# A change to a kernel

A Trainium2 kernel in raw Bass. Each change is traced through the code before it is run; then its result is given, and at the end why.

## The inputs

From the reference program:

~~~python
D_MODEL = 1024
BATCH = 1
SEQ = 256
DEPTH = 1
HEAD_DIM = 64
SCALE = HEAD_DIM ** -0.5
EPS = 1e-6
NEG = -1e30
DIL_PAIRS = ((128, 1), (512, 4), (2048, 16))
N_DIL_GROUPS = len(DIL_PAIRS)
HEADS_A = 8
WIDTH_A = N_DIL_GROUPS * HEADS_A * HEAD_DIM
OUT_A = HEADS_A * HEAD_DIM
ROT_DIM_A = HEAD_DIM // 4
THETA_PARTIAL = 500000.0
HEADS_B_Q = 8
HEADS_B_KV = 2
WIDTH_B_Q = HEADS_B_Q * HEAD_DIM
WIDTH_B_KV = HEADS_B_KV * HEAD_DIM
OUT_B = WIDTH_B_Q
Q_BLOCK = 128
GRID_W = 64
THETA_AXIAL = 10000.0
N_BRANCHES = 2
IN_COLS = 3 * WIDTH_A + WIDTH_B_Q + 2 * WIDTH_B_KV + N_BRANCHES * D_MODEL
N_EXPERTS = 32
TOP_K = 4
D_FF = 1024
SWIGLU_LIMIT = 7.0
SWIGLU_ALPHA = 1.702
EXPERT_BLOCK = 128
DEPTH_2 = 2
N_MIXERS = 3
GDN_DK = 128
GDN_DV = 128
GDN_HEADS = D_MODEL // GDN_DK
GDN_CONV = 4
GDN_CHUNK = 64
GDN_QK = GDN_HEADS * GDN_DK
GDN_V = GDN_HEADS * GDN_DV
GDN_IN = 2 * GDN_QK + 2 * GDN_V + 2 * GDN_HEADS
MOBA_DH = 128
MOBA_HEADS = D_MODEL // MOBA_DH
MOBA_BLOCK = 256
def setup_inputs(seed=0):
    out = dict(first_inputs(seed))
    for name, value in second_inputs(seed + 1).items():
        if name != "x":
            out[name + "_2"] = value
    return out
def setup_inputs(seed=0):
    import zlib
    import numpy as np
    out = dict(_drawn_inputs(seed))
    spreads = {}
    factors = {'qn_a': 3.053,
     'kn_a': 5.092,
     'qn_b': 3.459,
     'b_gate_up': 4.705,
     'b_down': 5.343,
     'a_norm_g_2': 22.807}
    for name, (base, spread) in spreads.items():
        noise = np.random.default_rng([zlib.crc32(name.encode()), seed]).standard_normal(out[name].shape)
        drawn = base * np.exp(spread * noise) if base else spread * noise
        out[name] = jnp.asarray(drawn.astype(out[name].dtype))
    for name, factor in factors.items():
        out[name] = (out[name] * factor).astype(out[name].dtype)
    return out
~~~

## The kernel

This version passes the check below. Parts that the changes do not touch are left out, as marked.

~~~python
from contextlib import ExitStack
import numpy as np
import concourse.bass as bass
from concourse import mybir
F32 = mybir.dt.float32
F32R = mybir.dt.float32r
I32 = mybir.dt.int32
U32 = mybir.dt.uint32
ALU = mybir.AluOpType
ACT = mybir.ActivationFunctionType
AX = mybir.AxisListType.X
P = 128
S = 256
NT = S // P
D = 1024
# ... lines 16 to 23 left out
MAXBLK = S * TOPK // BLK + NE
# ... lines 25 to 31 left out
def shape_constants():
# ... lines 33 to 37 left out
    pos = np.arange(S, dtype=np.float32)
# ... lines 39 to 43 left out
    cos_a = np.concatenate([c, c, np.ones((S, 48))], 1)
    sin_a = np.concatenate([-s, s], 1)
    cr, sr = angles((np.arange(S) // 64).astype(np.float32), 16, 10000.0)
    cc, sc = angles((np.arange(S) % 64).astype(np.float32), 16, 10000.0)
# ... lines 48 to 59 left out
    q, k = np.arange(S)[:, None], np.arange(S)[None, :]
# ... lines 61 to 92 left out
W_CHUNKS = ([("q_b", 0, 4608, 512), ("kv_b", 0, 5120, 256)] +
# ... lines 94 to 96 left out
            [("gate", j, 5376 + 512 * j, 512) for j in range(4)])
# ... lines 98 to 105 left out
                events.append(("half", c, tile, half))
# ... lines 107 to 154 left out
TURN_GDN = 16
# ... lines 156 to 222 left out
            events.append(("half", c, tile, 0))
# ... lines 224 to 230 left out
            events.append(("half", c, tile, 1))
# ... lines 232 to 246 left out
def program(nc, t, out):
    ctx = ExitStack()
    with ctx:
# ... lines 250 to 254 left out
        late = sb("late", [P, NT * NG * S])
        res = sb("res", [P, NT, D])
        with ExitStack() as low_scope:
            pre_low = low_scope.enter_context(nc.sbuf_tensor("pre_low", [P, KD, S], F32R))
# ... lines 259 to 267 left out
        with ExitStack() as first_scope:
# ... lines 269 to 271 left out
            with ExitStack() as high_scope:
                pre_high = high_scope.enter_context(nc.sbuf_tensor("pre_high", [P, KD, S], F32R))
            actT = sb1("actT", [P, KD, S])
            with ExitStack() as o_scope:
                o_scope.enter_context(nc.sbuf_tensor("ahead_of_o", [P, 3072], F32))
                oT_parts = o_scope.enter_context(nc.sbuf_tensor("oT_parts", [P, 2, 2, 4, S], F32R))
# ... lines 278 to 280 left out
        act_parts = sb("act_parts", [P, 2, KD, S], F32R)
        hid_parts = sb("hid_parts", [P, 2, 22, S], F32R)
        sb("arena_rest", [P, 17920 - 13312])
        ps = ctx.enter_context(nc.psum_tensor("ps", [P, 8, 512], F32))
# ... lines 285 to 310 left out
        qT_a, kT_a = area(0, 12, S), area(3072, 12, S)
        v_a = area(6144, NT, 1536)
        qT_b, kT_b, v_b = area(9216, 4, S), area(10240, S), area(10496, NT, P)
# ... lines 314 to 327 left out
        xT = area(6144, KD, S)
# ... lines 329 to 357 left out
        v_step, a_step, p_step = sem("vector_step"), sem("scalar_step"), sem("pool_step")
# ... lines 359 to 400 left out
        (late_in, ba_in, ln_in, silu_done, gd_logits, gd_soft, gd_g, gd_gc, gd_cols, gd_decay,
         un_turned, un_squared, un_summed, un_scale, un_ready, un_back, un_evac, v_turned, v_scaled,
         gd_pair, gd_diff, gd_e, gd_lt, iv_ct, iv_t1, iv_t1s, iv_y, iv_x, fin_pe, fin_dve, fin_act,
         o_squared, o_summed, o_scale, o_gated, ln_mean, ln_square, ln_scale, ln_done,
# ... lines 405 to 423 left out
        qT, kT = area(0, H2, S), area(2048, H2, S)
        vT = ring[:, 5, 0:H2 * S].rearrange("p (h n) -> p h n", n=S)
        aT = area(4096, 4, 512)
        vb = area(6144, 4, 512)
        k_dec, k_beta = area(8192, 2, 512), area(9216, 2, 512)
        o_gdn = area(8192, NT, D)
# ... lines 430 to 433 left out
        conv = area(10240, 2, S)
# ... lines 435 to 437 left out
        U0, w1T = area(2048, 2, 512), area(3072, 2, 512)
        state, U1 = area(10240, 2, 512), area(11264, 2, 512)
# ... lines 440 to 457 left out
        qT_m, kT_m, v_m = area(2048, H2, S), area(4096, H2, S), area(6144, NT, D)
        o_m = area(8192, NT, D)
        heads_m, swap_m = area(10240, 2, 512), area(11264, P)
        probs_m, probsT_m = area(11392, 2, S), area(11904, S)
# ... lines 462 to 628 left out
        def _(pe):
# ... lines 630 to 666 left out
            def scores(u):
                if u < PAIR_UNITS:
# ... lines 669 to 672 left out
                    for kv in range(2):
                        q = slice(64 * kv, 64 * kv + 64)
                        mm = pe.matmul(ps[:, 4 + kv, 0:S], qT_b[q, pair, tile * P:(tile + 1) * P],
                                       kT_b[q, :], start=True, stop=True)
                else:
# ... lines 678 to 682 left out
                    for g in range(NG):
                        mm = pe.matmul(ps[:, 4 + g // 2, (g % 2) * S:(g % 2 + 1) * S],
# ... lines 685 to 693 left out
            def weighted(u):
                pe.wait_ge(pt_act, u + 1)
                pe.wait_ge(probs_ready, min(u + 2, UNITS))
                if u < PAIR_UNITS:
                    pe.wait_ge(v_ready, 2)
                    for kv in range(2):
                        for kt in range(2):
                            j = 2 * kv + kt
                            mm = pe.matmul(ps[:, 5, S + 64 * kv:S + 64 * kv + 64],
# ... lines 703 to 705 left out
                else:
# ... lines 707 to 711 left out
                    for j in range(6):
                        g, kt = divmod(j, 2)
                        mm = pe.matmul(ps[:, 5, S:S + 64], probsT[:, j * P:(j + 1) * P],
# ... lines 715 to 939 left out
            for kind, n in GDN_TIMELINE:
                if kind == "conv":
# ... lines 942 to 944 left out
                    for k in range(KD):
                        at = P * (n % 4)
                        mm = pe.matmul(ps[:, g % GB, 0:S], raw_place(load, KD, 512)[:, k, at:at + P],
# ... lines 948 to 965 left out
                elif kind == "unit_turn":
# ... lines 967 to 970 left out
                    src = (qT, kT)[which]
# ... lines 972 to 978 left out
                else:
# ... lines 980 to 988 left out
                    elif kind == "pair":
# ... lines 990 to 995 left out
                        for j in range(4):
# ... lines 997 to 1002 left out
                            mm = pe.matmul(ps[:, 7, c], kT[:, h, s], qT[:, h, s], start=True,
                                           stop=True)
                        mm.then_inc(gd_pair, 1)
                    elif kind == "left_turn":
                        pe.wait_ge(iv_x, FIRST_XT[n])
                        if n == 0:
                            pe.wait_ge(v_scaled, 4)
                        else:
                            pe.wait_ge(iv_x, FIRST_X[n - 1])
                        for j, at in eighths:
                            mm = pe.matmul(ps[at, 3, j], XT_64[at, n, j], ident[at, at], start=True,
                                           stop=True)
                        mm.then_inc(iv_y, 1)
            for z in range(2, 4):
                read_out(pe, G_Z + z)
            def left_product(n):
                group, b = n % 4, 4 * (n % 2)
                if n < 20:
                    pe.wait_ge(iv_ct, n + 1)
                pe.wait_ge(iv_x, 8 + n - 3 if n > 3 else FIRST_X[n])
                if n >= 2:
                    pe.wait_ge(iv_t1s, n - 1)
                if n < 20:
                    for j, at in eighths:
                        mm = pe.matmul(ps[at, b, j], level_ct[at, n % 2, j], X_64[at, group, j],
                                       start=True, stop=True)
                else:
                    for j in range(4):
                        c = slice(64 * j, 64 * j + 64)
                        mm = pe.matmul(ps[64:P, b, c], LT[0:64, group, j * P + 64:(j + 1) * P],
                                       X_64[0:64, group, c], start=True, stop=True)
                mm.then_inc(iv_t1, 1)
            def both_products(n):
                group, b = n % 4, 4 * (n % 2)
                pe.wait_ge(iv_t1s, n + 1)
                if n >= 2:
                    pe.wait_ge(iv_x, 8 + n - 1)
                if n < 20:
                    for j, at in eighths:
                        pe.matmul(ps[at, b + 1, j], XT_64[at, group, j], left[at, n % 2, j],
                                  start=True, stop=True)
                    for j, at in eighths:
                        mm = pe.matmul(ps[at, b + 2, j], left[at, n % 2, j], XT_64[at, group, j],
                                       start=True, stop=True)
                else:
                    for j in range(4):
                        c = slice(64 * j, 64 * j + 64)
                        mm = pe.matmul(ps[0:64, b + 2, c], left[64:P, n % 2, c],
                                       XT_64[64:P, group, c], start=True, stop=True)
                mm.then_inc(iv_y, 1)
            for n in range(24 + 2):
                if n < 24:
                    left_product(n)
                if n >= 2:
                    both_products(n - 2)
            def batch(bank, lhs, rhs, wait):
                for s_, v_ in wait:
                    pe.wait_ge(s_, v_)
                for j in range(4):
                    c = slice(j * P, (j + 1) * P)
                    mm = pe.matmul(ps[:, bank, c], lhs(c), rhs(c), start=True, stop=True)
                mm.then_inc(fin_pe, 1)
            for half in range(2):
                batch(half, lambda c: XT[:, half, c], lambda c: vb[:, half, c],
                      [(iv_x, 8 + 24), (iv_ct, 24)])
# ... lines 1068 to 1091 stand in the diff
            def mixer_out(g, load, first, layer, between):
                for tile in range(NT):
                    for n in range(2):
                        at = None
                        if (tile, n) == (0, 1) and between:
                            at = (KD // 2, between)
# ... lines 1098 to 1104 stand in the diff
                    j, tile = divmod(i, 2)
                    read_out(pe, up_product(layer, j, tile))
                    if layer + i:
                        pe.wait_ge(hid_split, 12 * layer + i)
                    for c in range(FFN_CHUNKS[j] // P):
                        mm = pe.transpose(ps[:, 3, c * P:(c + 1) * P],
                                          hidden[:, i % 2, c * P:(c + 1) * P], ident)
                    mm.then_inc(hid_turned, 1)
                g = G_FFN[layer]
                for tile in range(NT):
                    for part_ in range(2):
                        second(g + 2 * tile + part_, tok(tile), LOAD_FFN[layer] + part_, KD, 512,
                               (TURN_LN1[layer], tile),
                               (2, lambda: turn_normed(4 * layer + 1))
                               if (tile, part_) == (0, 1) else None)
                g += 4
                for j, n in list(enumerate(FFN_CHUNKS))[1:]:
                    for part_ in range(2):
                        for tile in range(NT):
                            second(g, tok(tile), LOAD_FFN[layer] + 2 * j + part_, KD, n)
                            g += 1
                            if part_ == 0:
                                turn_hidden(2 * j - 2 + tile)
                def w2_piece(n, piece, tile):
                    k0, k1 = W2_PARTS[piece]
                    load = LOAD_FFN[layer] + 12 + 3 * n + piece
                    i = g + 2 * n + tile
                    if piece == 0:
                        pe.wait_ge(gemm_free[i % GB], i // GB)
                    s_ = slice(tile * P, (tile + 1) * P)
                    kn = k1 - k0
                    for k in range(kn):
                        split_wait(load, k, kn)
                        mm = exact(ps[:, i % GB, :],
                                   (hid_high[:, k0 + k, s_], hid_low[:, k0 + k, s_]),
                                   [part_place(load, a, kn, 512)[:, k, :] for a in range(2)],
                                   start=(k0 + k == 0), stop=(k0 + k == 21))
                    if piece == 2:
                        mm.then_inc(gemm_ready, 1)
                    elif tile:
                        mm.then_inc(w2_used, 1)
                for piece in range(3):
                    if piece == 2:
                        turn_hidden(10)
                        turn_hidden(11)
                    pe.wait_ge(hid_split, 12 * layer + 4 * (piece + 1))
                    for tile in range(NT):
                        w2_piece(0, piece, tile)
                for tile in range(NT):
                    w2_piece(1, 0, tile)
                for tile in range(NT):
                    w2_piece(1, 1, tile)
                    if layer == 0 and tile:
                        pe.wait_ge(ln_done, 3)
                        turn(6, 0, res)
                    w2_piece(1, 2, tile)
            feed_forward(0)
            m = 0
            for event in MOBA_TIMELINE:
                if event[0] == "half":
                    _, c, tile, half = event
                    g = G_MOBA + 2 * c + tile
                    load = LOAD_MOBA + c
# ... lines 1168 to 1224 left out
        def _(act):
# ... lines 1226 to 1235 left out
            for tile in range(NT):
                for b in range(2):
                    s_ = (slice(None), slice(4 * b, 4 * b + 4), slice(tile * P, (tile + 1) * P))
                    act.wait_ge(turn_done, 2 * tile + b + 1)
                    act.activation(pre_high[s_], xT[s_], ACT.Copy).then_inc(act_high_done, 1)
            def cast_quarter(load, q):
# ... lines 1242 to 1253 left out
                act.activation(part_place(load, 0, kn, n)[:, s_, :],
                               slot(raw_slot(load), kn, n)[:, s_, :], ACT.Copy).then_inc(pre_cast, 1)
            m = 0
            e = 0
            for event in TIMELINE:
# ... lines 1259 to 1261 left out
                if event[0] == "half" and event[3] == 1:
# ... lines 1263 to 1270 left out
                    if kind == "kv_b":
                        act.activation(v_b[:, tile, :], ps[:, bank, P:2 * P], ACT.Copy)\
# ... lines 1273 to 1282 left out
                    elif kind == "v_a":
                        act.activation(v_a[:, tile, group * 512:(group + 1) * 512], ps[:, bank, :],
                                       ACT.Copy).then_inc(gemm_free[bank], 1)
# ... lines 1286 to 1293 left out
                elif event[0] == "turn_heads":
# ... lines 1295 to 1304 left out
                    act.activation(dst, src, ACT.Copy).then_inc(heads_evac, 1)
                    e += 1
                elif event[0] == "attend":
                    i = event[1]
                    if 0 <= i - 1 < UNITS:
                        act.wait_ge(probs_turned, i)
                        act.activation(probsT[:, 0:512], ps[:, 6, :], ACT.Copy).then_inc(pt_act, 1)
                    if i < UNITS:
# ... lines 1313 to 1315 left out
                        if i < PAIR_UNITS:
                            for kv in range(2):
                                ins = act.activation(probs[:, kv * S:(kv + 1) * S],
                                                     ps[:, 4 + kv, 0:S], ACT.Exp,
# ... lines 1320 to 1325 left out
            for b in range(2):
                for tile in range(NT):
                    act.wait_ge(o_turned, 2 * b + tile + 1)
                    act.activation(oT_parts[:, 0, b, :, tile * P:(tile + 1) * P],
                                   ps[:, 4 + 2 * b + tile, :].rearrange("p (c s) -> p c s", s=P),
                                   ACT.Copy).then_inc(act_high_done, 1)
# ... lines 1332 to 1351 left out
            for tile in range(NT):
                for b in range(2):
                    act.wait_ge(turned, 4 + 2 * tile + b + 1)
                    act.activation(pre_high[:, 4 * b:4 * b + 4, tile * P:(tile + 1) * P],
                                   ps[:, 4 + 2 * tile + b, :].rearrange("p (k n) -> p k n", n=P),
                                   ACT.Copy).then_inc(act_high_done, 1)
# ... lines 1358 to 1373 left out
            act.activation(gate_sumT.rearrange("p a b -> p (a b)"), ps[:, 3, 0:2 * P], ACT.Copy)\
# ... lines 1375 to 1378 left out
            with act.Fori(0, blocks) as b:
# ... lines 1380 to 1382 left out
                act.activation(weightsT.rearrange("p a b -> p (a b)"), ps[:, 1, 0:2 * P], ACT.Copy)\
                    .then_inc(m_gtsb, 1)
                act.wait_ge(used[5], b + 1)
                act.activation(y_e, ps[:, 3, :], ACT.Copy).then_inc(m_y, 1)
            for tile in range(NT):
                for b in range(2):
                    act.wait_ge(turned, TURN_X2 + 2 * tile + b + 1)
                    act.activation(actT[:, 4 * b:4 * b + 4, tile * P:(tile + 1) * P],
                                   ps[:, 4 + 2 * tile + b, :].rearrange("p (k n) -> p k n", n=P),
                                   ACT.Copy).then_inc(turn_done, 1)
            act.wait_ge(gd_logits, 1)
            step.on(act.activation(beta, ba[:, :, 0:8], ACT.Sigmoid))
            step.on(act.activation(e_alog, a_log, ACT.Exp))
            n = step.on(act.activation(nab[:, :, 0:8], nab[:, :, 0:8], ACT.Exp))
            act.wait_ge(a_step, n)
            act.activation(lsp[:, :, 0:8], nab[:, :, 0:8], ACT.Ln, bias=ones_col).then_inc(gd_soft, 1)
            for kind, n in GDN_TIMELINE:
                if kind == "conv":
                    read_out(act, G_QKV + n)
                    act.activation((qT, kT, vT)[n // 8][:, n % 8, :], conv[:, n % 2, :], ACT.Silu)\
                        .then_inc(silu_done, 1)
                elif kind == "z":
                    g = G_Z + n
                    act.wait_ge(gemm_ready, g + 1)
                    act.activation(z_rows[:, n % 2, (n // 2) * 512:(n // 2) * 512 + 512],
                                   ps[:, g % GB, :], ACT.Silu).then_inc(gemm_free[g % GB], 1)
                elif kind == "sums":
                    act.wait_ge(gd_cols, 1)
                    step.on(act.activation(e_cum, cum, ACT.Exp))
                    act.activation(k_scale, rest, ACT.Exp).then_inc(gd_decay, 1)
                elif kind == "unit_turn":
                    act.wait_ge(un_turned, n + 1)
                    if n:
                        act.wait_ge(un_summed, n)
                    act.activation(unit_sq, ps[:, 4 + n % 2, :], ACT.Square).then_inc(un_squared, 1)
                elif kind == "unit_back":
                    which, half, tile = n // 4, (n // 2) % 2, n % 2
                    act.wait_ge(un_back, n + 1)
                    act.activation((qT, kT)[which][:, 4 * half:4 * half + 4, tile * P:(tile + 1) * P],
                                   ps[:, 6 + n % 2, :].rearrange("p (j n) -> p j n", n=P), ACT.Copy)\
                        .then_inc(un_evac, 1)
                elif kind == "pair":
                    act.wait_ge(gd_diff, n + 1)
                    act.activation(decay[:, n % 2], decay[:, n % 2], ACT.Exp).then_inc(gd_e, 1)
            def cast_part(load, q):
                k, n = LOAD_SHAPES[load]
                if q == 0:
                    act.wait_ge(loaded2[load % len(RAW_SLOTS)], 16 * (load // len(RAW_SLOTS) + 1))
                    if load >= LOAD_GDN_OUT + 2:
                        used_up(act, load - 2)
                w = k // parts_of(load)
                s_ = slice(w * q, w * q + w)
                act.activation(part_place(load, 0, k, n)[:, s_, :], raw_place(load, k, n)[:, s_, :],
                               ACT.Copy).then_inc(pre_cast, 1)
            def cast_load(load):
                for q in range(parts_of(load)):
                    cast_part(load, q)
            def turn_high(first, tile):
                for b in range(2):
                    act.wait_ge(turned, first + 2 * tile + b + 1)
                    act.activation(act_high[:, 4 * b:4 * b + 4, tile * P:(tile + 1) * P],
                                   ps[:, 4 + 2 * tile + b, :].rearrange("p (k n) -> p k n", n=P),
                                   ACT.Copy).then_inc(act_high_done, 1)
            for n in range(24):
                act.wait_ge(iv_t1, n + 1)
                if n >= 2:
                    act.wait_ge(iv_y, 4 + n - 1)
                rows_64 = slice(0 if n < 20 else 64, P)
                act.activation(left[rows_64, n % 2], ps[rows_64, 4 * (n % 2), 0:256], ACT.Copy)\
                    .then_inc(iv_t1s, 1)
                if n in GDN_SPLITS:
                    cast_part(*GDN_SPLITS[n])
            for i, dst in enumerate((U0[:, 0], U0[:, 1], w1T[:, 0], w1T[:, 1])):
                act.wait_ge(fin_pe, i + 1)
# ... lines 1457 to 1469 stand in the diff
            def ln_squares(i):
                act.wait_ge(ln_mean, i + 1)
                if i % 2:
                    act.wait_ge(ln_square, i)
                act.activation(junk, res[:, i % 2, :], ACT.Square, bias=ln_mu[:, i % 2:i % 2 + 1],
                               accum_out=ln_var[:, i % 2:i % 2 + 1]).then_inc(ln_square, 1)
            def ln_load(place, g_name, b_name, layer):
                act.dma_start(ln_rows[place][:, 0, :], everyone(g_name, layer * D, D))\
                    .then_inc(ln_in, 16)
                act.dma_start(ln_rows[place][:, 1, :], everyone(b_name, layer * D, D))\
                    .then_inc(ln_in, 16)
            def feed_forward(layer):
                for i in range(12):
                    j, tile = divmod(i, 2)
                    n = FFN_CHUNKS[j]
                    g = gate_product(layer, j, tile)
                    act.wait_ge(gemm_ready, g + 1)
                    if i == 0:
                        act.wait_ge(ln_square, 4 * layer + 2)
                    if j:
                        read_out(act, up_product(layer, j - 1, tile))
                    act.activation(silu_g[:, tile, 0:n], ps[:, g % GB, 0:n], ACT.Silu)\
                        .then_inc(gemm_free[g % GB], 1)
                    if j:
                        hidden_out(layer, i - 2)
                    if tile:
                        cast_load(LOAD_FFN[layer] + 2 * j + 2)
                        cast_load(LOAD_FFN[layer] + 2 * j + 3)
                cast_load(LOAD_FFN[layer] + 14)
                hidden_out(layer, 10)
                hidden_out(layer, 11)
                for load in range(LOAD_FFN[layer] + 15, LOAD_FFN[layer] + 18):
                    cast_load(load)
            def mixer_norm(layer):
                first = LOAD_FFN[layer]
                ln_squares(4 * layer)
                cast_part(first, 0)
                turn_high(TURN_LN1[layer], 0)
                for q in range(1, 4):
                    cast_part(first, q)
                cast_part(first + 1, 0)
                ln_squares(4 * layer + 1)
                for q in range(1, 4):
                    cast_part(first + 1, q)
                ln_load(1, "ln2_g_2", "ln2_b_2", layer)
                turn_high(TURN_LN1[layer], 1)
            def hidden_out(layer, i):
                j, tile = divmod(i, 2)
                k = FFN_CHUNKS[j] // P
                act.wait_ge(hid_turned, 12 * layer + i + 1)
                act.activation(hid_high[:, 4 * j:4 * j + k, tile * P:(tile + 1) * P],
                               ps[:, 3, 0:k * P].rearrange("p (j n) -> p j n", n=P), ACT.Copy)\
                    .then_inc(hid_evac, 1)
            act.wait_ge(iv_t1, 24)
            ln_load(0, "ln1_g_2", "ln1_b_2", 0)
            turn_high(TURN_GDN, 1)
            mixer_norm(0)
            feed_forward(0)
            ln_squares(2)
            cast_part(LOAD_MOBA, 0)
            turn_high(TURN_MOBA_IN, 0)
            for q in range(1, 4):
# ... lines 1532 to 1536 left out
            for event in MOBA_TIMELINE:
                if event[0] == "half" and event[3]:
# ... lines 1539 to 1542 left out
                    if kind == "v":
                        act.activation(v_m[:, tile, half * 512:(half + 1) * 512], ps[:, g % GB, :],
                                       ACT.Copy).then_inc(gemm_free[g % GB], 1)
                    else:
# ... lines 1547 to 1549 left out
                        act.activation(four_heads(heads_m[:, m % 2]), four_heads(ps[:, g % GB, :]),
                                       ACT.Copy).then_inc(mb_copied, 1)
                        m += 1
                elif event[0] == "turn_heads":
# ... lines 1554 to 1556 left out
                    act.activation((qT_m if kind == "q" else kT_m)
                                   [:, 4 * half:4 * half + 4, tile * P:(tile + 1) * P],
                                   ps[:, 3, :].rearrange("p (j n) -> p j n", n=P), ACT.Copy)\
# ... lines 1560 to 1563 left out
                elif event[0] == "attend":
# ... lines 1565 to 1574 left out
                    if 0 <= i - 1 < MOBA_UNITS:
# ... lines 1576 to 1580 left out
                        act.activation(probsT_m[:, 0:n], ps[:, 6, 0:n], ACT.Copy).then_inc(mb_pt, 1)
# ... lines 1582 to 1588 left out
        def _(dve):
# ... lines 1590 to 1603 left out
            def low_part(load, q):
# ... lines 1605 to 1608 left out
                dve.tensor_tensor(part_place(load, 1, k, n)[:, s_, :],
                                  raw_place(load, k, n)[:, s_, :],
                                  part_place(load, 0, k, n)[:, s_, :], ALU.subtract)\
# ... lines 1612 to 1615 left out
            def turn_low(first, tile):
                for b in range(2):
                    dve.wait_ge(act_high_done, PRE_HIGHS + first - TURN_GDN + 2 * tile + b + 1)
                    s_ = (slice(None), slice(4 * b, 4 * b + 4), slice(tile * P, (tile + 1) * P))
                    dve.tensor_tensor(act_low[s_], ps[:, 4 + 2 * tile + b, :]
                                      .rearrange("p (k n) -> p k n", n=P), act_high[s_],
                                      ALU.subtract).then_inc(turn_done, 1)
# ... lines 1623 to 1630 left out
            def low_quarter(load, q):
# ... lines 1632 to 1634 left out
                dve.tensor_tensor(part_place(load, 1, kn, n)[:, s_, :],
                                  slot(raw_slot(load), kn, n)[:, s_, :],
                                  part_place(load, 0, kn, n)[:, s_, :], ALU.subtract)\
# ... lines 1638 to 1665 left out
            for tile in range(NT):
                for b in range(2):
                    s_ = (slice(None), slice(4 * b, 4 * b + 4), slice(tile * P, (tile + 1) * P))
                    dve.wait_ge(act_high_done, 2 * tile + b + 1)
                    dve.tensor_tensor(pre_low[s_], xT[s_], pre_high[s_], ALU.subtract)\
# ... lines 1671 to 1673 left out
            for event in TIMELINE:
# ... lines 1675 to 1677 left out
                if event[0] == "half" and event[3] == 1:
# ... lines 1679 to 1736 left out
                    elif kind == "gate":
# ... lines 1738 to 1744 left out
                elif event[0] == "attend":
                    i = event[1]
                    u = i - 2
                    if 0 <= u < UNITS:
# ... lines 1749 to 1751 left out
                        if u < PAIR_UNITS:
                            pair, tile = divmod(u, 2)
                            dst = o_b[:, tile].rearrange("p (k j e) -> p k j e", k=2, e=HD)[:, :, pair]
                            dve.tensor_tensor(dst, ps[:, 5, S:S + 128]
# ... lines 1756 to 1758 left out
                        else:
                            h, tile = divmod(u - PAIR_UNITS, 2)
                            dve.tensor_scalar(o_a[:, tile, h * HD:(h + 1) * HD], ps[:, 5, S:S + HD],
                                              inv[:, 0:1], None, ALU.mult).then_inc(o_ready, 1)
                    u = i - 1
                    if 0 <= u < UNITS:
                        if u >= PAIR_UNITS:
                            dve.wait_ge(probs_turned, u + 1)
                            dve.tensor_copy(probsT[:, 512:768], ps[:, 7, 0:S]).then_inc(pt_dve, 1)
# ... lines 1768 to 1772 left out
                    if i < UNITS:
                        dve.wait_ge(scores_ready, i + 1)
                        if i < PAIR_UNITS:
                            n = step.on(dve.tensor_reduce(peak, ps[:, 4:6, 0:S], AX, ALU.max))
# ... lines 1777 to 1788 left out
            for b in range(2):
                for tile in range(NT):
                    s_ = slice(tile * P, (tile + 1) * P)
                    dve.wait_ge(act_high_done, 4 + 2 * b + tile + 1)
                    dve.tensor_tensor(oT_parts[:, 1, b, :, s_],
                                      ps[:, 4 + 2 * b + tile, :].rearrange("p (c s) -> p c s", s=P),
                                      oT_parts[:, 0, b, :, s_], ALU.subtract).then_inc(oT_ready, 1)
# ... lines 1796 to 1821 left out
            for tile in range(NT):
                for b in range(2):
                    s_ = (slice(None), slice(4 * b, 4 * b + 4), slice(tile * P, (tile + 1) * P))
                    dve.wait_ge(act_high_done, 8 + 2 * tile + b + 1)
                    dve.tensor_tensor(pre_low[s_], ps[:, 4 + 2 * tile + b, :]
                                      .rearrange("p (k n) -> p k n", n=P), pre_high[s_],
                                      ALU.subtract).then_inc(turn_done, 1)
# ... lines 1829 to 1968 left out
            for q in (1, 3):
                low_rows = slice(NE * q, NE * q + NE)
                ins = dve.tensor_tensor(bias_parts[low_rows], raw_bias[low_rows],
                                        bias_parts[low_rows], ALU.subtract)
# ... lines 1973 to 2029 left out
            four_v = lambda ap: ap.rearrange("p (j n) -> p j n", n=P)
            by_64 = lambda ap: ap.rearrange("p (h n) -> p h n", n=64)
            def pair_decay(group):
# ... lines 2033 to 2035 left out
                for j in range(4):
                    at = 8 * tile + 4 * half + j
                    ins = dve.tensor_scalar(e[:, j * P:(j + 1) * P], ps[:, 4, j * P:(j + 1) * P],
                                            cum[:, at:at + 1], 0.0, ALU.subtract, ALU.min)
# ... lines 2040 to 2043 left out
                c = step.on(dve.tensor_tensor(aT[:, group], ps[:, 7, :], e, ALU.mult))
                d = step.on(dve.tensor_tensor(LT[:, group], ps[:, 6, :], e, ALU.mult))
                after(c)
                step.on(dve.tensor_tensor(four_v(aT[:, group]), four_v(aT[:, group]),
                                          tri[:, None, :].broadcast_to([P, 4, P]), ALU.mult))
                after(d)
                full, by = four_v(LT[:, group]), four_v(ps[:, 5, :])
# ... lines 2051 to 2056 left out
            def first_left(group):
# ... lines 2058 to 2064 left out
                dve.tensor_tensor(x3, ident_64[:, None, :].broadcast_to([P, 4, 64]), x3,
                                  ALU.subtract).then_inc(iv_x, 1)
# ... lines 2067 to 2071 left out
            for kind, n in GDN_TIMELINE:
                if kind == "conv":
                    g = G_QKV + n
                    x, y = ps[:, g % GB, 0:S], conv[:, n % 2, :]
# ... lines 2076 to 2079 left out
                    for back in (1, 2, 3):
                        after(c)
                        ins = dve.scalar_tensor_tensor(y[:, back:], x[:, 0:S - back],
# ... lines 2083 to 2087 left out
                elif kind == "sums":
                    dve.wait_ge(gd_gc, 1)
                    c = step.on(dve.tensor_copy(cum, ps[:, 3, 0:16]))
                    after(c)
                    dve.tensor_tensor(rest, ps[:, 3, 16:24], cum[:, 0:8], ALU.subtract)\
                        .then_inc(gd_cols, 1)
                    dve.wait_ge(gd_decay, 1)
                    c = step.on(dve.tensor_tensor(bg, beta[:, 1, :], e_cum[:, 8:16], ALU.mult))
                    after(c)
                elif kind == "unit_turn":
                    which, half, tile = n // 4, (n // 2) % 2, n % 2
                    r = unit_ss[:, 4 * (n % 2):4 * (n % 2) + 4]
                    dve.wait_ge(un_squared, n + 1)
                    dve.tensor_reduce(r, four_v(unit_sq), AX, ALU.add).then_inc(un_summed, 1)
                    dve.wait_ge(un_scale, n + 1)
                    if n >= 2:
                        dve.wait_ge(un_back, n - 1)
                    dve.scalar_tensor_tensor(four_v(unit[:, n % 2]), four_v(ps[:, 4 + n % 2, :]),
                                             1.0 if which else HD2 ** -0.5,
                                             r[:, :, None].broadcast_to([P, 4, P]), ALU.mult,
                                             ALU.mult).then_inc(un_ready, 1)
                    dve.wait_ge(un_ready, n + 1)
                    if which:
                        by = (k_scale if tile == 0 else bg)[:, 4 * half:4 * half + 4]
                        c = step.on(dve.tensor_tensor(
                            four_v((k_dec if tile == 0 else k_beta)[:, half]), four_v(unit[:, n % 2]),
                            by[:, :, None].broadcast_to([P, 4, P]), ALU.mult))
                elif kind == "v_turn":
                    half, tile = n // 2, n % 2
                    dve.wait_ge(v_turned, n + 1)
                    dve.tensor_tensor(four_v(vb[:, 2 * tile + half]), four_v(ps[:, 3, :]),
                                      beta[:, tile, 4 * half:4 * half + 4, None]
                                      .broadcast_to([P, 4, P]), ALU.mult).then_inc(v_scaled, 1)
                elif kind == "pair":
                    pair_decay(n)
                    if n == 0:
                        dve.wait_ge(late_in, 16)
                    first_left(n)
            copy_left(3)
            for place in range(len(RAW_SLOTS), RING):
                dve.wait_ge(used[expert_chunk_in(place)], blocks)
            for z in range(4):
                read_out(dve, G_Z + z)
            def gained(tile):
                z = z_rows[:, tile, :].rearrange("p (h n) -> p h n", n=P)
                return step.on(dve.tensor_tensor(z, z, o_gain[:, None, :].broadcast_to([P, 8, P]),
                                                 ALU.mult))
            for n in range(24):
                group, b = n % 4, 4 * (n % 2)
                dve.wait_ge(iv_y, 4 + n + 1)
                if n < 20:
                    step.on(dve.tensor_tensor(X_64[:, group], X_64[:, group], ps[:, b + 1, 0:256],
                                              ALU.subtract))
                    dve.tensor_tensor(XT_64[:, group], XT_64[:, group], ps[:, b + 2, 0:256],
                                      ALU.subtract).then_inc(iv_x, 1)
                else:
                    if n == 20:
                        dve.wait_ge(iv_ct, 20)
                    dve.tensor_scalar(four_v(XT[:, group])[0:64, :, 64:P],
                                      by_64(ps[0:64, b + 2, 0:256]), -1.0, None, ALU.mult)\
                        .then_inc(iv_x, 1)
                if n in (1, 3):
                    z_gained = gained(n // 2)
# ... lines 2151 to 2167 stand in the diff
                halves = []
# ... lines 2169 to 2175 stand in the diff
                return halves[1]
            def head_sums(tile):
                dve.wait_ge(o_squared, 2 * tile + 2)
                dve.tensor_reduce(o_ss[:, 8 * tile:8 * tile + 8],
                                  junk_o.rearrange("p (h n) -> p h n", n=P), AX, ALU.add)\
                    .then_inc(o_summed, 1)
            def scaled_heads(tile, gated):
                dve.wait_ge(o_scale, tile + 1)
                after(gated)
# ... lines 2185 to 2205 stand in the diff
            turn_low(TURN_GDN, 1)
            def ln_add(tile, n, g):
                dve.wait_ge(gemm_ready, g + 1)
                part_ = res[:, tile, n * 512:(n + 1) * 512]
                dve.scalar_tensor_tensor(part_, part_, ALPHA, ps[:, g % GB, :], ALU.mult, ALU.add,
                                         accum_out=ln_sum[:, 2 * tile + n:2 * tile + n + 1])\
                    .then_inc(gemm_free[g % GB], 1)
            def norm_sum(i, products):
                tile = i % 2
                for g in products:
                    read_out(dve, g)
                mu = ln_mu[:, tile:tile + 1]
                c = step.on(dve.tensor_tensor(mu, ln_sum[:, 2 * tile:2 * tile + 1],
                                              ln_sum[:, 2 * tile + 1:2 * tile + 2], ALU.add))
                after(c)
                dve.tensor_scalar(mu, mu, -1.0 / D, None, ALU.mult).then_inc(ln_mean, 1)
                dve.wait_ge(ln_mean, i + 1)
            def norm_rows(i, place):
                tile = i % 2
                x = res[:, tile, :]
                dve.wait_ge(ln_in, 32 * (i // 2 + 1))
                if i:
                    dve.wait_ge(ln_done, i)
                c = step.on(dve.scalar_tensor_tensor(ln_gained, x, ln_mu[:, tile:tile + 1],
                                                     ln_rows[place][:, 0, :], ALU.add, ALU.mult))
                dve.wait_ge(ln_scale, i + 1)
                after(c)
                dve.scalar_tensor_tensor(x, ln_gained, ln_var[:, tile:tile + 1],
                                         ln_rows[place][:, 1, :], ALU.mult, ALU.add)\
                    .then_inc(ln_done, 1)
            def mixer_norm(layer, g):
                first = LOAD_FFN[layer]
                for n in range(2):
                    ln_add(0, n, g + n)
                norm_sum(4 * layer, (g, g + 1))
                norm_rows(4 * layer, 0)
                ln_add(1, 0, g + 2)
                low_part(first, 0)
                turn_low(TURN_LN1[layer], 0)
                low_part(first, 1)
                low_part(first, 2)
                ln_add(1, 1, g + 3)
                norm_sum(4 * layer + 1, (g + 2, g + 3))
                low_part(first, 3)
                low_part(first + 1, 0)
                norm_rows(4 * layer + 1, 0)
                for q in range(1, 4):
                    low_part(first + 1, q)
                turn_low(TURN_LN1[layer], 1)
            def feed_forward(layer, next_load):
                first = LOAD_FFN[layer]
                def hidden_split(i):
                    j, tile = divmod(i, 2)
                    k = FFN_CHUNKS[j] // P
                    s_ = (slice(None), slice(4 * j, 4 * j + k), slice(tile * P, (tile + 1) * P))
                    dve.wait_ge(hid_evac, 12 * layer + i + 1)
                    dve.tensor_tensor(hid_low[s_], ps[:, 3, 0:k * P]
                                      .rearrange("p (j n) -> p j n", n=P), hid_high[s_],
                                      ALU.subtract).then_inc(hid_split, 1)
                def gated_hidden(j, tile):
                    n = FFN_CHUNKS[j]
                    i = 2 * j + tile
                    u = up_product(layer, j, tile)
# ... lines 2269 to 2300 left out
                if next_load:
                    low_part(next_load, 0)
                    turn_low(TURN_MOBA_IN, 0)
# ... lines 2304 to 2310 left out
                if next_load:
                    turn_low(TURN_MOBA_IN, 1)
# ... lines 2313 to 2315 left out
            for event in MOBA_TIMELINE:
                if event[0] == "half" and event[3]:
# ... lines 2318 to 2326 left out
                    x3, y3 = four_v(ps[:, g % GB, :]), four_v(heads_m[:, m % 2])
# ... lines 2328 to 2376 left out
            for tile in range(NT):
                turn_low(TURN_MOBA_OUT, tile)
# ... lines 2379 to 2394 left out
def kernel(**inputs):
# ... lines 2396 to 2408 left out
    out = nc.dram_tensor("out_0_dram", (1, S, D), _mybir.dt.float32, kind="ExternalOutput").ap()
# ... lines 2410 to 2412 left out
~~~

## The check

Each version is built for the chip and then run in the instruction-level simulator with its race detector on. The run must end, and the outputs must be finite and agree with the reference within bounds. A version can fail by a data race, a semaphore race, a deadlock, NaN or inf, wrong values, a read of memory that it has not written, or a refusal by the build. The simulator fills memory that was never written with NaN and refuses most reads of bytes that still belong to an earlier tile.

## Change 1, to the kernel above

~~~diff
--- before.py
+++ after.py
@@ -1068,24 +1068,27 @@
             for half in range(2):
                 batch(2 + half, lambda c: k_beta[:, half, c], lambda c: XT[:, 2 + half, c], [])
             for half in range(2):
+                batch(half, lambda c: aT[:, half, c], lambda c: U0[:, half, c],
+                      [(fin_act, half + 1)])
+            for half in range(2):
                 batch(4 + half, lambda c: XT[:, 2 + half, c], lambda c: vb[:, 2 + half, c], [])
             for half in range(2):
-                batch(6 + half, lambda c: k_dec[:, half, c], lambda c: U0[:, half, c],
-                      [(fin_act, half + 1)])
-            for half in range(2):
-                batch(half, lambda c: aT[:, half, c], lambda c: U0[:, half, c], [])
+                batch(6 + half, lambda c: k_dec[:, half, c], lambda c: U0[:, half, c], [])
             for half in range(2):
                 batch(2 + half, lambda c: w1T[:, half, c], lambda c: state[:, half, c],
-                      [(fin_act, 2 + half + 1), (fin_dve, 3 + half)])
+                      [(fin_act, 2 + half + 1), (fin_dve, half + 1)])
             for half in range(2):
-                batch(4 + half, lambda c: qT[:, 4 * half + c.start // P, P:S],
-                      lambda c: state[:, half, c], [(fin_dve, half + 1)])
-            for half in range(2):
-                batch(6 + half, lambda c: aT[:, 2 + half, c], lambda c: U1[:, half, c],
-                      [(fin_dve, 4 + half + 1)])
+                batch(half, lambda c: qT[:, 4 * half + c.start // P, P:S],
+                      lambda c: state[:, half, c], [(o_squared, half + 1)])
             def turn_gated(tile):
                 pe.wait_ge(o_gated, tile + 1)
                 turn(4, tile, o_gated_rows)
+            pe.wait_ge(fin_act, 6)
+            turn_gated(0)
+            for half in range(2):
+                batch(6 + half, lambda c: aT[:, 2 + half, c], lambda c: U1[:, half, c],
+                      [(fin_dve, 2 + half + 1)])
+            pe.wait_ge(fin_dve, 6)
             def turn_normed(i):
                 pe.wait_ge(ln_done, i + 1)
                 turn(5, i % 2, res)
@@ -1098,7 +1101,6 @@
                         if (tile, n) == (1, 1):
                             at = (2, lambda: turn_normed(4 * layer))
                         second(g + 2 * tile + n, tok(tile), load + n, KD, 512, (first, tile), at)
-            turn_gated(0)
             mixer_out(G_GDN_OUT, LOAD_GDN_OUT, TURN_GDN, 0, lambda: turn_gated(1))
             def feed_forward(layer):
                 def turn_hidden(i):
@@ -1457,13 +1459,16 @@
                 act.wait_ge(iv_y, 4 + 24)
                 act.activation(dst, ps[:, i, :], ACT.Copy).then_inc(fin_act, 1)
             for half in range(2):
-                act.wait_ge(fin_pe, 9 + half)
+                act.wait_ge(fin_pe, 5 + half)
                 act.activation(junk_o[:, half * 512:(half + 1) * 512], ps[:, half, :], ACT.Square)\
                     .then_inc(o_squared, 1)
+            for half in range(2):
+                act.wait_ge(fin_pe, 7 + half)
+                act.activation(U1[:, half], ps[:, 4 + half, :], ACT.Copy).then_inc(fin_act, 1)
             turn_high(TURN_GDN, 0)
             act.wait_ge(o_summed, 1)
             for half in range(2):
-                act.wait_ge(fin_dve, 9 + half)
+                act.wait_ge(fin_dve, 7 + half)
                 act.activation(junk_o[:, half * 512:(half + 1) * 512],
                                o_gdn[:, 1, half * 512:(half + 1) * 512], ACT.Square)\
                     .then_inc(o_squared, 1)
@@ -2151,17 +2156,6 @@
                 if n in GDN_SPLITS:
                     low_part(*GDN_SPLITS[n])
             dve.wait_ge(iv_y, 4 + 24)
-            for half in range(2):
-                dve.wait_ge(fin_pe, 5 + half)
-                dve.tensor_copy(U1[:, half], ps[:, 4 + half, :]).then_inc(fin_dve, 1)
-            for half in range(2):
-                dve.wait_ge(fin_pe, 7 + half)
-                dve.tensor_copy(state[:, half], ps[:, 6 + half, :]).then_inc(fin_dve, 1)
-            dve.wait_ge(fin_dve, 2)
-            for half in range(2):
-                dve.wait_ge(fin_pe, 11 + half)
-                dve.tensor_tensor(U1[:, half], U1[:, half], ps[:, 2 + half, :], ALU.subtract)\
-                    .then_inc(fin_dve, 1)
             row_half = lambda ap, tile, half: ap[:, tile, half * 512:(half + 1) * 512]
             after(z_gained)
             def gate(tile):
@@ -2169,7 +2163,7 @@
                 for half in range(2):
                     src = ps[:, half, :] if tile == 0 else row_half(o_gdn, 1, half)
                     if tile == 0:
-                        dve.wait_ge(o_squared, half + 1)
+                        dve.wait_ge(fin_pe, 5 + half)
                     halves.append(step.on(dve.tensor_tensor(
                         row_half(o_gated_rows, tile, half), src, row_half(z_rows, tile, half),
                         ALU.mult)))
@@ -2185,21 +2179,29 @@
                 o3 = o_gated_rows[:, tile, :].rearrange("p (h n) -> p h n", n=P)
                 dve.tensor_tensor(o3, o3, o_ss[:, 8 * tile:8 * tile + 8, None]
                                   .broadcast_to([P, 8, P]), ALU.mult).then_inc(o_gated, 1)
+            gated = gate(0)
             head_sums(0)
-            gated = gate(0)
+            for half in range(2):
+                dve.wait_ge(fin_pe, 9 + half)
+                dve.tensor_copy(state[:, half], ps[:, 6 + half, :]).then_inc(fin_dve, 1)
+            scaled_heads(0, gated)
+            for half in range(2):
+                dve.wait_ge(fin_act, 5 + half)
+                dve.wait_ge(fin_pe, 11 + half)
+                dve.tensor_tensor(U1[:, half], U1[:, half], ps[:, 2 + half, :], ALU.subtract)\
+                    .then_inc(fin_dve, 1)
             for half in range(2):
                 dve.wait_ge(fin_pe, 13 + half)
-                dve.tensor_tensor(four_v(row_half(o_gdn, 1, half)), four_v(ps[:, 4 + half, :]),
+                dve.tensor_tensor(four_v(row_half(o_gdn, 1, half)), four_v(ps[:, half, :]),
                                   e_cum[:, 8 + 4 * half:12 + 4 * half, None].broadcast_to([P, 4, P]),
                                   ALU.mult).then_inc(fin_dve, 1)
-            scaled_heads(0, gated)
+            turn_low(TURN_GDN, 0)
             for half in range(2):
-                dve.wait_ge(fin_dve, 7 + half)
+                dve.wait_ge(fin_dve, 5 + half)
                 dve.wait_ge(fin_pe, 15 + half)
                 dve.tensor_tensor(row_half(o_gdn, 1, half), row_half(o_gdn, 1, half),
                                   ps[:, 6 + half, :], ALU.add).then_inc(fin_dve, 1)
-            turn_low(TURN_GDN, 0)
-            dve.wait_ge(fin_dve, 10)
+            dve.wait_ge(fin_dve, 8)
             gated = gate(1)
             head_sums(1)
             scaled_heads(1, gated)
~~~

### Trace

1. The hunks in order.
- PE: aT·U0 moves to `fin_pe` 5,6 (banks 0,1), XT·vb to 7,8 (banks 4,5), and k_dec·U0 to 9,10 (banks 6,7). w1T·state stays at 11,12 (banks 2,3) with `fin_dve` 1,2. qT·state stays at 13,14 but moves to banks 0,1 with `o_squared` 1,2. `turn_gated(0)` goes before aT·U1 (15,16, banks 6,7), followed by a wait for `fin_dve` 6.
- PE: the old `turn_gated(0)` before `mixer_out` goes.
- ACT: the squares wait for `fin_pe` 5,6. U1 is copied by ACT at `fin_pe` 7,8 (`fin_act` 5,6). The second squares wait for `fin_dve` 7,8.
- DVE: the early U1 copy, state copy and U1 subtract go.
- DVE: `gate(0)` waits for `fin_pe` 5,6 instead of `o_squared` 1,2.
- DVE: the order becomes gate(0), head_sums(0), state copy, scaled_heads(0), U1 subtract, o_gdn scale from banks 0,1, turn_low, o_gdn add, and a wait for `fin_dve` 8.

2. Numbering of `fin_pe`. U0 gives 1,2 and w1T gives 3,4. The new order then gives aT·U0 5,6; U1 7,8; state 9,10; w1T·state 11,12; qT·state 13,14; aT·U1 15,16. The consumers match: squares and gate at 5+half, U1 copy at 7+half, state copy at 9+half, subtract at 11+half, scale at 13+half, add at 15+half.

3. Numbering of `fin_dve`. State copy gives 1,2; U1 subtract 3,4; o_gdn scale 5,6; add 7,8. Batches 11,12 wait for 1,2, and batches 15,16 for 2+half+1 = 3,4. The add waits for 5,6, ACT's second squares for 7,8, and DVE for 8. All agree. `fin_act` runs 1..4 for U0 and w1T, then 5,6 for U1, which the subtract and the PE wait name correctly.

4. Can the new order wait in a circle? Besides the waits of 1,2 on `iv_x` and `iv_ct`, PE issues 1..10 with needs only on `fin_act` 1,2. DVE's gate(0) needs `fin_pe` 5,6, head_sums(0) needs `o_squared` 2, and the state copy needs `fin_pe` 9,10. None needs a later PE batch. Batches 11..14 then need `fin_act` 3,4, `fin_dve` 1,2 and `o_squared` 1,2. `turn_gated(0)` needs `o_gated` 1, which scaled_heads(0) gives before DVE asks for `fin_pe` 11. The subtract then releases 15,16. The scale needs only 13,14, and its `fin_dve` 6 releases PE. turn_low(0) needs ACT's turn_high(0), which stands before `act.wait_ge(o_summed, 1)`. No cycle appears in the printed lines.

5. Does PE overwrite banks still being read? Batch 5 on bank 0 waits for `fin_act` 1, after the U0 copy. Batch 13 on bank 0 must follow the ACT square (`o_squared` 1) and the DVE gate read. Batch 11 waited for `fin_dve` 1, raised by the state copy behind both gate instructions. The Trainium skill's PSUM page gives VectorE a strict FIFO queue, and `left_product` likewise reads X_64 under an `iv_x` raised by the following XT instruction. Batch 15 on bank 6 follows the state copy (`fin_dve` 1). turn_gated(0), taken as banks 4,5 because turn_high(TURN_GDN, 0) reads `4 + 2 * tile + b`, follows `fin_act` 6. The mixer's writes to banks 0..2 follow `fin_dve` 6, which covers the scale reads and the subtracts. These overwrites are ordered.

6. Are the moved operands ready? U0 is ready at `fin_act` 1,2, and the later k_dec batches inherit both waits on PE. State is in SBUF at `fin_dve` 1,2. ACT writes U1 at 11264..12287 and DVE subtracts after `fin_act` 5,6; PE reads it after 3,4. An ACT Copy from fp32 PSUM to SBUF is legal, and the subtract has one PSUM input. Whether `junk_o` or `o_gated_rows` shares bytes with an operand that batches 7..10 still read depends on left-out lines, so it stays undecided.

7. What orders the two readers of banks 0 and 1? ACT runs:
`act.wait_ge(fin_pe, 5 + half)` then `act.activation(junk_o..., ps[:, half, :], ACT.Square)`.
DVE runs, in gate(0):
`dve.wait_ge(fin_pe, 5 + half)` then a `tensor_tensor` whose `src = ps[:, half, :]`.
For half = 0 both wait for `fin_pe` 5 and read bank 0, all 128 partitions and 512 columns. For half = 1 both wait for 6 and read bank 1. Before the change, DVE waited for `o_squared` half+1, so its read followed the ACT read.

8. Does another edge separate them? DVE's earlier waits are `iv_y` 28 and `after(z_gained)`, both concerned with work older than batch 5. ACT's earlier waits are `fin_pe` 1..4 and `iv_y` 28. head_sums(0) waits for `o_squared` 2, but it now stands after gate(0). ACT waits for no DVE step before its square; `o_summed` comes later. Nothing orders the pair in either direction.

9. Does read against read matter? No value is changed, so an ordinary byte race would not arise. The Trainium skill's PSUM page, however, says that ScalarE and VectorE on one bank and quadrant at once raise `PSUM_COLLISION`, reads against reads included, and that colliding readers mostly get wrong data. It asks for semaphores by bank, not by address. With both engines released by the same increment, overlap is also the expected timing unless ACT is still behind on its w1T copies.

10. Is the same gap opened elsewhere? The U1 copy is the only reader of banks 4,5 at that time. The state copy alone reads 6,7, the subtract 2,3, and the scale 0,1. turn_high and turn_low are ordered by `act_high_done`. ACT may read bank 4 while DVE reads bank 6, which are different banks. So only the gate and square pair is exposed.

11. Weighing. Counts, operands and progress hold. The one fault found is the unordered ACT and DVE access to banks 0 and 1, present on every schedule as a missing edge and likely as real overlap. The forecast is a PSUM bank conflict reported as a race. The remaining doubt is whether the detector reports two reads.

Verdict before the run: it fails with a data race (chance of passing: 22 in 100).

### Result

The version failed with a data race.

~~~text
PsumBankConflict: PSUM bank conflict (core 0): Activation READ(ps) and the earlier DVE READ(ps) both use PSUM bank 0, partitions 0-31, and nothing orders them: the earlier instruction is DVE instruction #1186 and engine Activation is only synchronized with DVE instructions through #1185.
Prior Instruction I-9413 : DVE TensorTensor wait:S[gdn_products]>=5 out=[dt.float32@arena_set+12288:[[17920, 128], [1, 512]]] in=[dt.float32@ps_set:[[4096, 128], [1, 512]], dt.float32@rows_set:[[2048, 128], [1, 512]]] op=AluOpType.mult  update:S[vector_step]++1
Current Instruction I-7401 : ACT Activation wait:S[gdn_products]>=5 out=[dt.float32@arena_set+14336:[[17920, 128], [1, 512]]] in=[dt.float32@ps_set:[[4096, 128], [1, 512]], 0, 1, 0] func=ActivationFunctionType.Square  update:S[gdn_o_squared]++1
~~~

## Trying a fix

Step 7 of the trace found this fault. Activation is the `junk_o` square (I-7401) and DVE is the `gate(0)` product (I-9413). Both wait only for gdn_products >= 5 and read bank 0; half 1 has the same gap at 6 on bank 1. Waiting for `o_squared` in `gate` orders both.

~~~diff
--- before.py
+++ after.py
@@ -2164,5 +2164,5 @@
                     src = ps[:, half, :] if tile == 0 else row_half(o_gdn, 1, half)
                     if tile == 0:
-                        dve.wait_ge(fin_pe, 5 + half)
+                        dve.wait_ge(o_squared, half + 1)
                     halves.append(step.on(dve.tensor_tensor(
                         row_half(o_gated_rows, tile, half), src, row_half(z_rows, tile, half),
~~~

Each gate read now follows the ACT square of its bank, which itself follows `fin_pe` 5 or 6. ACT needs only `fin_pe` 1 to 6 and earlier work for these squares, so no cycle arises, and no count changes. The remaining risk is step 6: `junk_o` and `o_gated_rows` are still written while PE may run batches 7 to 10, and the place of `XT` is not printed. That could show a hidden second race. Chance of passing: 69 in 100.

The patched version passed the check.

The run confirms that an edge from ACT's square to DVE's gate read ends the fault on banks 0 and 1, and that no further fault shows in the simulator; the patched version was not run on a chip. The patch cures the fault. It gives up the change's release of `gate(0)` straight from `fin_pe`, so the two reads of a half cannot overlap, and it keeps the rest of the reordering. The forecast's risk over `XT` rested on left-out lines, and the run did not bear it out.

## Why change 1 failed

The rule that decides the case comes from the message and from the Trainium skill's PSUM page: engines are kept apart by bank and quadrant, reads against reads included. Before the change, `dve.wait_ge(o_squared, half + 1)` protected these lines. On a chip, overlapping ScalarE and VectorE reads were measured as `PSUM_COLLISION`, status 1004, with mostly wrong data; this kernel's own overlap was not run on one.

The trace in hindsight. The forecast before the run was right, and by the true cause. Steps 7 and 8 decided it and hold, and so does the recount of `fin_pe` to 16, `fin_dve` to 8 and `fin_act` to 6. The last doubt, "whether the detector reports two reads", is settled: it does. The doubt in step 6 about `junk_o` and `o_gated_rows` rested on left-out lines. The message places these writes for half 0 at arena offsets 14336 and 12288, and the patched version passed without moving them, which supports the layout in the simulator. Step 5 took the banks of `turn_gated(0)` from its readers, an inference that the printed code supports.

To carry over. When a reordering changes which semaphore releases a PSUM reader, list every TensorE, ScalarE and VectorE access to that bank and find the edge between each pair that is on different engines and shares a quadrant. A shared wait on the producing matmul orders neither reader against the other, and two reads of one bank and quadrant still conflict.
